# A change to a kernel

A Trainium2 kernel in raw Bass. Each change is traced through the code before it is run; then its result is given, and at the end why.

## The inputs

From the reference program:

~~~python
D_MODEL = 1024
BATCH = 1
SEQ = 512
DEPTH = 2
N_MIXERS = 2
N_RET_LAYERS = (DEPTH + 1) // 2
N_GDN_LAYERS = DEPTH // 2
RET_HEADS = 4
RET_QK_DIM = D_MODEL // RET_HEADS
RET_V_DIM = 2 * D_MODEL // RET_HEADS
RET_QK_W = RET_HEADS * RET_QK_DIM
RET_V_W = RET_HEADS * RET_V_DIM
RET_IN_W = 2 * RET_QK_W + 2 * RET_V_W
RET_CHUNK = 128
ROPE_BASE = 10000.0
GDN_HEADS = 8
GDN_K_DIM = D_MODEL // GDN_HEADS
GDN_V_DIM = D_MODEL // GDN_HEADS
GDN_QK_W = GDN_HEADS * GDN_K_DIM
GDN_V_W = GDN_HEADS * GDN_V_DIM
GDN_CONV_CH = 2 * GDN_QK_W + GDN_V_W
GDN_IN_W = GDN_CONV_CH + GDN_V_W + 2 * GDN_HEADS
GDN_CHUNK = 64
CONV_WIDTH = 4
D_FF = 4 * D_MODEL
EPS = 1e-6
kernel_name = "hybrid_retention_gated_deltanet_trunk"
_drawn_inputs = setup_inputs
def setup_inputs(seed: int = 0) -> dict:
    key = jax.random.key(seed)
    ks = jax.random.split(key, 16)
    nr, nd = N_RET_LAYERS, N_GDN_LAYERS
    nrm = jax.random.normal
    x = nrm(ks[0], (BATCH, SEQ, D_MODEL), jnp.float32)
    norm_gains = 1.0 + 0.02 * nrm(ks[1], (DEPTH, 4, D_MODEL), jnp.float32)
    ret_w_in = nrm(ks[2], (nr, D_MODEL, RET_IN_W), jnp.float32) * D_MODEL ** -0.5
    ret_gn_gain = 1.0 + 0.02 * nrm(ks[3], (nr, RET_V_W), jnp.float32)
    ret_w_out = nrm(ks[4], (nr, RET_V_W, D_MODEL), jnp.float32) * RET_V_W ** -0.5
    gdn_w_in = nrm(ks[5], (nd, D_MODEL, GDN_IN_W), jnp.float32) * D_MODEL ** -0.5
    gdn_conv_w = nrm(ks[6], (nd, CONV_WIDTH, GDN_CONV_CH), jnp.float32) * CONV_WIDTH ** -0.5
    gdn_a_log = jnp.log(jax.random.uniform(ks[7], (nd, GDN_HEADS), jnp.float32, 1.0, 16.0))
    dt = jnp.exp(jax.random.uniform(ks[8], (nd, GDN_HEADS), jnp.float32,
                                    float(np.log(1e-3)), float(np.log(1e-1))))
    gdn_dt_bias = dt + jnp.log(-jnp.expm1(-dt))
    gdn_norm_gain = 1.0 + 0.02 * nrm(ks[9], (nd, GDN_V_DIM), jnp.float32)
    gdn_w_out = nrm(ks[10], (nd, GDN_V_W, D_MODEL), jnp.float32) * GDN_V_W ** -0.5
    mlp_w_up = nrm(ks[11], (DEPTH, D_MODEL, D_FF), jnp.float32) * D_MODEL ** -0.5
    mlp_w_down = nrm(ks[12], (DEPTH, D_FF, D_MODEL), jnp.float32) * D_FF ** -0.5
    return {"x": x, "norm_gains": norm_gains,
            "ret_w_in": ret_w_in, "ret_gn_gain": ret_gn_gain, "ret_w_out": ret_w_out,
            "gdn_w_in": gdn_w_in, "gdn_conv_w": gdn_conv_w, "gdn_a_log": gdn_a_log,
            "gdn_dt_bias": gdn_dt_bias, "gdn_norm_gain": gdn_norm_gain, "gdn_w_out": gdn_w_out,
            "mlp_w_up": mlp_w_up, "mlp_w_down": mlp_w_down}
def setup_inputs(seed=0):
    import zlib
    import numpy as np
    out = dict(_drawn_inputs(seed))
    spreads = {}
    factors = {}
    for name, (base, spread) in spreads.items():
        noise = np.random.default_rng([zlib.crc32(name.encode()), seed]).standard_normal(out[name].shape)
        drawn = base * np.exp(spread * noise) if base else spread * noise
        out[name] = __import__('jax').numpy.asarray(drawn.astype(out[name].dtype))
    for name, factor in factors.items():
        out[name] = (out[name] * factor).astype(out[name].dtype)
    return out
~~~

## The kernel

This version passes the check below. Parts that the changes do not touch are left out, as marked.

~~~python
from contextlib import ExitStack
import numpy as np
import concourse.bass as bass
from concourse import mybir
F32 = mybir.dt.float32
F32R = mybir.dt.float32r
U8 = mybir.dt.uint8
BF16 = mybir.dt.bfloat16
ALU = mybir.AluOpType
ACT = mybir.ActivationFunctionType
AX = mybir.AxisListType
P = 128
D = 1024
T = 512
KT = D // P
TT = T // P
FF = 4 * D
EPS = 1e-6
RH, RQK, RV = 4, D // 4, 2 * D // 4
VT = 2 * D // P
GH = 8
GDN_IN = 4 * D + 2 * GH
CONV = 4
UNITS = GH * TT
BLOCK = 32
CK = 4
GC = 512
HALF_TILES = FF // 2 // P
def shape_constants():
    half = RQK // 2
    inv_freq = (np.float32(10000.0) ** (-np.arange(half, dtype=np.float32) / np.float32(half))).astype(np.float32)
    angle = (np.arange(T, dtype=np.float32)[None, :] * inv_freq[:, None]).astype(np.float32)
    rope = np.stack([np.cos(angle), np.sin(angle)], axis=1).astype(np.float32)
    gap = np.arange(T)[None, :] - np.arange(P)[:, None]
    log_gamma = np.log1p(-(2.0 ** (-5.0 - np.arange(RH, dtype=np.float64))))
    decay = np.where(gap[:, None, :] >= 0, np.exp(log_gamma[None, :, None] * np.maximum(gap, 0)[:, None, :]), 0.0)
    decay = (decay * RQK ** -0.5).astype(np.float32)
    row, col = np.arange(P)[:, None], np.arange(P)[None, :]
    square = np.stack([
        (row == col), (row <= col), np.ones((P, P)),
    ], axis=1).astype(np.float32)
    return {"rope": rope, "decay": decay, "square": square}
class Plan:
    def __init__(self, nc):
        self.nc = nc
        self.at = (nc.sbuf_base + 63) // 64 * 64
    def place(self, size):
        at, self.at = self.at, self.at + (size + 31) // 32 * 32
        assert self.at <= self.nc.sbuf_usable_end, (self.at, self.nc.sbuf_usable_end)
        return at
    def tile(self, name, shape, dtype, at=None):
        size = int(np.prod(shape[1:])) * {U8: 1, BF16: 2}.get(dtype, 4)
        if at is None:
            at = self.place(size)
        return self.nc.alloc_sbuf_tensor_at(name, list(shape), dtype, offset=at)
def hybrid_trunk(nc, x, norm_gains, ret_w_in, ret_gn_gain, ret_w_out, gdn_w_in, gdn_conv_w, gdn_a_log,
                 gdn_dt_bias, gdn_norm_gain, gdn_w_out, mlp_w_up, mlp_w_down, rope_c, decay_c, square_c,
                 out):
    plan = Plan(nc)
    KB = 1024
    square = plan.tile("square", [P, 3, P], F32)
    ident, tri, ones = (square[:, n, :] for n in range(3))
    dump_at = plan.place(2 * KB)
    dump = plan.tile("dump", [P, D], BF16, dump_at)
    stat = plan.tile("stat", [P, 12, TT], F32)
    plan.at = (plan.at + 511) // 512 * 512
    resid = plan.tile("resid", [P, TT, D], F32)
    act_at = plan.place(32 * KB)
    act_hi = plan.tile("act_hi", [P, KT, T], F32R, act_at)
    act_lo = plan.tile("act_lo", [P, KT, T], F32R, act_at + 16 * KB)
    w_raw = plan.tile("w_raw", [P, 2, CK, GC], F32)
    w_hi = plan.tile("w_hi", [P, 2, CK, GC], F32R)
    w_lo = plan.tile("w_lo", [P, 2, CK, GC], F32R)
    gains_at = plan.place(8 * KB)
    gains = plan.tile("gains", [P, 2, D], F32, gains_at)
    SS_MIX, ROOT_MIX, SS_RES, ROOT_RES, NEWTON, RSTD_MIX, RSTD_RES, EPS_COL, SS_HALF, HALF_EPS = \
        0, 1, 2, 3, 4, 7, 8, 9, 10, 11
    eps = stat[:, EPS_COL, 0:1]
    big_at = plan.place(0)
    def big(name, shape, dtype, kb):
        made = plan.tile(name, shape, dtype, big_at + int(kb * KB))
        size = int(np.prod(shape[1:])) * {U8: 1, BF16: 2}.get(dtype, 4)
        assert big_at + int(kb * KB) + size <= nc.sbuf_usable_end
        return made
    normed = big("normed", [P, 2, D], F32, 64)
    mix = big("mix", [P, TT, D], F32, 80)
    warm = big("warm", [P, P + T], BF16, 0)
    raw_side = [big(f"raw_side{n}", [P, CK, GC], F32, 80 + 8 * n) for n in range(2)]
    RAW = [w_raw[:, 0, :, :], w_raw[:, 1, :, :]] + [t[:, :, :] for t in raw_side]
    qk_t = big("qk_t", [P, 2 * KT, T], F32, 0)
    v_tm = big("v_tm", [P, TT, 2 * D], F32, 32)
    gate = big("gate", [P, TT, 2 * D], F32, 64)
    rope_tmp = big("rope_tmp", [P, 4, T], F32, 64)
    rope = big("rope", [P, 2, T], F32, 72)
    score = plan.tile("score", [P, 2, TT, T], F32, act_at)
    decay = plan.tile("decay", [P, RH, T], F32, act_at + 16 * KB)
    bn = plan.tile("bn", [P, RH * TT, 16], F32, act_at + 24 * KB)
    centred = plan.tile("centred", [P, 3, RV], F32, act_at + 26 * KB)
    BN_MEAN, BN_VAR, BN_ROOT, BN_NEWTON, BN_RSTD = 6, 7, 8, 9, 12
    y_hi = big("y_hi", [P, VT, T], F32R, 0)
    y_lo = big("y_lo", [P, VT, T], F32R, 32)
    hid_hi = big("hid_hi", [P, HALF_TILES, T], F32R, 0)
    hid_lo = big("hid_lo", [P, HALF_TILES, T], F32R, 32)
    relu = big("relu", [P, 4, T], F32, 64)
    side_hi = [big(f"side_hi{n}", [P, CK, GC], F32R, 8 * n) for n in range(4)]
    side_lo = [big(f"side_lo{n}", [P, CK, GC], F32R, 32 + 8 * n) for n in range(4)]
    HI = [w_hi[:, 0, :, :], w_hi[:, 1, :, :]] + [t[:, :, :] for t in side_hi]
    LO = [w_lo[:, 0, :, :], w_lo[:, 1, :, :]] + [t[:, :, :] for t in side_lo]
    TAIL_SLOTS = (0, 1, 0, 2)
    HEAD_SLOTS = [(0, 1, 4, 5), (0, 1, 3, 4), (0, 1, 3, 4), (0, 1, 4, 5)]
    relu_sq = big("relu_sq", [P, 4, T], F32, 72)
    gk = big("gk", [P, GH, T], F32, 0)
    gv = big("gv", [P, GH, T], F32, 16)
    gq = big("gq", [P, GH, T], F32, 32)
    gz = big("gz", [P, 2, TT, GC], F32, 48)
    neg_l_t = big("neg_l_t", [P, UNITS, P], F32, 64)
    k_tok = [plan.tile("k_tok0", [P, UNITS // 2, P], F32, gains_at), big("k_tok1", [P, UNITS // 2, P], F32, 64)]
    x_in = big("x_in", [P, GH, P], F32, 72)
    o_in = big("o_in", [P, GH, P], F32, 76)
    block_l = big("block_l", [P, BLOCK, BLOCK], F32, 56)
    block_tmp = big("block_tmp", [P, BLOCK, BLOCK], F32, 60)
    attn = big("attn", [P, UNITS, P], F32, 80)
    go_hi = big("go_hi", [P, KT, T], F32R, 0)
    go_lo = big("go_lo", [P, KT, T], F32R, 32)
    ba_hi = big("ba_hi", [P, KT, P], F32R, 32)
    ba_lo = big("ba_lo", [P, KT, P], F32R, 36)
    ba_t = big("ba_t", [P, T], F32, 56)
    ba_cols = big("ba_cols", [P, TT, 2 * GH], F32, 58)
    conv_rows = big("conv_rows", [CONV * 3 * KT, P], F32, 59)
    ba_raw = big("ba_raw", [P, KT, 2 * GH], F32, 96.25)
    col = big("col", [P, 13, UNITS], F32, 96.25)
    (BETA, G, NEG_GCUM, EXP_G, EXP_TOT, EXP_REST, SS_K, SS_Q, R_K, N_K, R_Q, S_U, S_V) = range(13)
    EXP_G_Q = SS_Q
    z_gain = big("z_gain", [P, P], F32, 97.875)
    conv_w = big("conv_w", [P, CONV, 3 * KT], F32, 98.875)
    head_rows = big("head_rows", [P, 4, GH], F32, 99.25)
    g_rows = big("g_rows", [UNITS, P], F32, 62)
    g_spread = nc.dram_tensor("g_spread", (UNITS, P), F32, kind="Internal").ap()
    ct = plan.tile("ct", [P, 16, UNITS], F32, dump_at)
    inv_t = plan.tile("inv_t", [P, UNITS, P], F32, act_at)
    upright = plan.tile("upright", [P, UNITS, BLOCK], F32, act_at + 16 * KB)
    half_prod = plan.tile("half_prod", [P, UNITS, BLOCK], F32, act_at + 20 * KB)
    pair = [plan.tile(f"pair{n}", [P, UNITS // 2, 2 * BLOCK], F32, act_at + (24 + 4 * n) * KB) for n in range(2)]
    states = [plan.tile(f"state{n}", [P, GH, P], F32, act_at + (16 + 12 * n) * KB) for n in range(2)]
    o_sq = plan.tile("o_sq", [P, GH, P], F32, act_at + 20 * KB)
    v_new = plan.tile("v_new", [P, GH, P], F32, act_at + 24 * KB)
    block_x = plan.tile("block_x", [P, BLOCK, BLOCK], F32, gains_at)
    squares = plan.tile("squares", [P, 2, TT, P], BF16, gains_at + 4 * KB)
    flipped = plan.tile("flipped", [P, UNITS, BLOCK], F32, gains_at + 4 * KB)
    on = plan.tile("on", [P, TT, 6, GH], F32, dump_at)
    tall = lambda b: b[:, :].rearrange("p (k t) -> p k t", k=4)
    count = [0, 0, 0]
    def take(groups, chunks):
        was = tuple(count)
        for n, more in enumerate((groups, groups * chunks, groups * (chunks - 1))):
            count[n] += more
        return was
    def take_mlp():
        return [(take(4, 2), take(2, 4)) for _ in range(2)]
    RET_QK, RET_V, RET_G, RET_OUT = take(4, 2), take(4, 2), take(4, 2), take(2, 4)
    MLP = [take_mlp()]
    GDN_K, GDN_V, GDN_Q, GDN_Z, GDN_OUT = (take(2, 2) for _ in range(5))
    MLP.append(take_mlp())
    CHUNKS = count[1]
    FIRST_CHUNK = [0, MLP[0][0][0][1], GDN_K[1], MLP[1][0][0][1]]
    NEXT_GROUP = [0, MLP[0][0][0][0], GDN_K[0], MLP[1][0][0][0], count[0]]
    GAIN_ROWS = [(None, (0, 0)), ((0, 1), (0, 2)), ((0, 3), (1, 0)), ((1, 1), (1, 2)), ((1, 3), None)]
    GAINS_LANDED = [16, 48, 80, 112, 128]
    with ExitStack() as ctx:
        bank = [ctx.enter_context(nc.psum_tensor(f"bank{n}", [P, T], F32)) for n in range(8)]
        sems = {}
        def sem(name):
            if name not in sems:
                sems[name] = ctx.enter_context(nc.semaphore(name))
            return sems[name]
        NEAR, FAR = slice(0, P // 2), slice(P // 2, P)
        QUARTERS = [slice(n * BLOCK, (n + 1) * BLOCK) for n in range(P // BLOCK)]
        Q_BANK = (2, 3, 4, 5, 6, 7, 4, 5)
        def batch_units(batch):
            return slice(batch * UNITS // 2, (batch + 1) * UNITS // 2)
        def small_cells(i):
            return slice(i * BLOCK, (i + 1) * BLOCK)
        def pair_cells(i):
            return slice(i * 2 * BLOCK, (i + 1) * 2 * BLOCK)
        def y_bank(n):
            return bank[n if n < 4 else 4 + n % 4]
        def turned(m, k):
            if m < 2:
                return bank[2 * m + k // 4][:, k % 4 * P:(k % 4 + 1) * P]
            return bank[k // 2][:, (2 + k % 2) * P:(3 + k % 2) * P]
        def turned_pieces(m):
            if m < 2:
                return [(4 * h, 4, tall(bank[2 * m + h])) for h in range(2)]
            return [(2 * q, 2, tall(bank[q])[:, 2:4, :]) for q in range(4)]
        class Chain:
            def __init__(self, eng, name):
                self.eng, self.sem, self.n = eng, sem(name), 0
            def link(self, ins):
                self.n += 1
                ins.then_inc(self.sem, 1)
                self.eng.wait_ge(self.sem, self.n)
        w_landed = [sem("w_landed0"), sem("w_landed1")]
        w_high = sem("w_high")
        w_ready = sem("w_ready")
        chunk_used = sem("chunk_used")
        bank_full = sem("bank_full")
        emptied = sem("emptied")
        block = ctx.enter_context(nc.Block())
        @block.sync
        def _(sp):
            def stream(start, groups, w, chunks, col0=0):
                c0 = start[1]
                rows = w.rearrange("(k p) n -> p k n", p=P)
                def load(g, j, cols):
                    if c0 or not isinstance(g, int):
                        sp.wait_ge(w_ready, g * (2 * chunks) + 2 * (c0 + j - 1))
                    sp.dma_start(w_raw[:, j % 2, :, :], rows[:, j * CK:(j + 1) * CK, cols])\
                        .then_inc(w_landed[j % 2], 16)
                if c0 == 0:
                    sp.dma_start(resid[:, 0, :], x[0, 0:P, :]).then_inc(sem("x_landed0"), 16)
                    sp.dma_start(gains[:, 1, :], norm_gains[0, 0, :].partition_broadcast(P))\
                        .then_inc(sem("gains_landed"), 16)
                    load(0, 0, slice(col0, col0 + GC))
                    load(0, 1, slice(col0, col0 + GC))
                    for m in (2, 3):
                        sp.dma_start(resid[:, m, :], x[0, m * P:(m + 1) * P, :]).then_inc(sem(f"x_landed{m}"), 16)
                    for j in range(2):
                        sp.dma_start(raw_side[j][:, :, :], rows[:, j * CK:(j + 1) * CK, GC:2 * GC])\
                            .then_inc(sem(f"side_landed{j}"), 16)
                    sp.wait_ge(sem("dve_low"), 1)
                with sp.Fori(0 if c0 else 2, groups) as g:
                    cols = bass.ds(sp.snap(g * GC + col0), GC)
                    for j in range(chunks):
                        load(g, j, cols)
            def stream_mlp(layer):
                for half, (up, down) in enumerate(MLP[layer]):
                    stream(up, 4, mlp_w_up[layer], 2, half * FF // 2)
                    stream(down, 2, mlp_w_down[layer, half * FF // 2:(half + 1) * FF // 2, :], 4)
            stream(RET_QK, 12, ret_w_in[0], 2)
            stream(RET_OUT, 2, ret_w_out[0], 4)
            sp.dma_start(ba_raw[:, :, :], gdn_w_in[0].rearrange("(k p) n -> p k n", p=P)[:, :, 4 * D:GDN_IN])\
                .then_inc(sem("ba_landed"), 16)
            stream_mlp(0)
            for start, first in ((GDN_K, D), (GDN_V, 2 * D), (GDN_Q, 0), (GDN_Z, 3 * D)):
                stream(start, 2, gdn_w_in[0], 2, first)
            stream(GDN_OUT, 2, gdn_w_out[0], 2)
            stream_mlp(1)
            for m in range(TT):
                sp.wait_ge(sem("residual_low"), m + 1)
                sp.dma_start(out[0, m * P:(m + 1) * P, 0:GC], resid[:, m, 0:GC]).then_inc(sem("stored"), 16)
                sp.wait_ge(sem("residual_done"), 3 * TT + m + 1)
                sp.dma_start(out[0, m * P:(m + 1) * P, GC:D], resid[:, m, GC:D]).then_inc(sem("stored"), 16)
            sp.wait_ge(sem("stored"), 16 * 2 * TT)
        @block.gpsimd
        def _(pool):
            def low_part(raw, before, slot, pieces=1):
                for half in range(2):
                    pool.wait_ge(w_high, before + (half + 1))
                    for n in range(pieces):
                        k = half * CK // 2 + n
                        kt = slice(k, k + CK // 2 // pieces)
                        done = nc.gpsimd.tensor_tensor(LO[slot][:, kt, :], RAW[raw][:, kt, :],
                                                       HI[slot][:, kt, :].bitcast(F32), ALU.subtract)
                    done.then_inc(w_ready, 1)
            def low_parts(first, last):
                with pool.Fori(first // 2, last // 2) as i:
                    for s in range(2):
                        low_part(s, i * 4 + 2 * s, s)
            def low_side(c, slot, pieces=1):
                low_part(c if c < 4 else c % 2, 2 * c, slot, pieces)
            def low_head(b):
                c = FIRST_CHUNK[b]
                for j in (0, 1, 2, 3):
                    low_side(c + j, HEAD_SLOTS[b][j])
            def norm_share(b):
                for m in range(2):
                    pool.wait_ge(sem("residual_done"), TT * (b - 1) + m + 1)
                    pool.wait_ge(sem("acts_transposed"), TT * (b - 1) + m + 3)
                    pool.wait_ge(sem("gains_landed"), GAINS_LANDED[b])
                    share = normed[:, m, GC:2 * GC]
                    nc.gpsimd.tensor_tensor(share, resid[:, m, GC:2 * GC], gains[:, 1, GC:2 * GC], ALU.mult)\
                        .then_inc(sem("share_gained"), 1)
            pool.memset(warm[:, :], 0.0).then_inc(sem("warm_cleared"), 1)
            low_side(0, 0)
            pool.wait_ge(w_high, 4)
            second = slice(CK // 2, CK)
            nc.gpsimd.tensor_tensor(LO[1][:, second, :], RAW[1][:, second, :], HI[1][:, second, :].bitcast(F32),
                                    ALU.subtract).then_inc(w_ready, 2)
            for j in (2, 3):
                low_side(j, HEAD_SLOTS[0][j])
            low_parts(4, RET_OUT[1] + 2)
            for n in range(RH * TT):
                h, m = n // TT, n % TT
                pool.wait_ge(sem("y_centred"), n + 1)
                y = gate[:, m, h * RV:(h + 1) * RV]
                nc.gpsimd.tensor_tensor(y, y, centred[:, n % 3, :], ALU.mult).then_inc(sem("y_gated"), 1)
            low_parts(RET_OUT[1] + 2, FIRST_CHUNK[1] - 2)
            low_side(FIRST_CHUNK[1] - 2, TAIL_SLOTS[2])
            low_side(FIRST_CHUNK[1] - 1, TAIL_SLOTS[3])
            norm_share(1)
            low_head(1)
            low_parts(FIRST_CHUNK[1] + 4, FIRST_CHUNK[2] - 2)
            low_side(FIRST_CHUNK[2] - 2, TAIL_SLOTS[2])
            low_side(FIRST_CHUNK[2] - 1, TAIL_SLOTS[3])
            norm_share(2)
            low_side(GDN_K[1], 0)
            low_side(GDN_K[1] + 1, 1)
            pool.wait_ge(bank_full, 4 * GDN_K[0])
            pool.memset(ba_hi[:, :, :].bitcast(F32), 0.0)
            pool.memset(ba_lo[:, :, :].bitcast(F32), 0.0).then_inc(sem("ba_cleared"), 1)
            low_side(GDN_K[1] + 2, HEAD_SLOTS[2][2])
            low_side(GDN_K[1] + 3, HEAD_SLOTS[2][3])
            low_parts(GDN_K[1] + 4, GDN_Q[1])
            def bound(h):
                pool.wait_ge(sem("tri_exped"), h + 1)
                units = attn[:, h * TT:(h + 1) * TT, :]
                nc.gpsimd.affine_select(units, units, [[0, TT], [1, P]], ALU.is_ge, 0.0, base=0, channel_multiplier=-1)                    .then_inc(sem("decay_made"), 1)
            for n in range(4):
                bound(2 * n)
                bound(2 * n + 1)
                low_side(GDN_Q[1] + n, n % 2)
            for c in range(GDN_Z[1], GDN_OUT[1]):
                low_side(c, c % 2, 2)
            pool.wait_ge(chunk_used, GDN_Z[2] + 2)
            pool.memset(inv_t[:, batch_units(0), :], 0.0).then_inc(sem("inv_t_cleared"), 1)
            pool.wait_ge(bank_full, 4 * GDN_OUT[0])
            pool.memset(inv_t[:, batch_units(1), :], 0.0).then_inc(sem("inv_t_cleared"), 1)
            pool.wait_ge(sem("inv_t_cleared"), 2)
            pool.wait_ge(sem("blocks_flipped"), 2)
            for batch in range(2):
                pool.memset(pair[batch][QUARTERS[0], :, BLOCK:2 * BLOCK], 0.0).then_inc(sem("pair_seeded"), 1)
                pool.wait_ge(sem("pair_seeded"), 3 * batch + 1)
                for i in range(2):
                    nc.gpsimd.tensor_copy(pair[batch][QUARTERS[i], :, small_cells(i)],
                                          upright[QUARTERS[i], batch_units(batch), :]).then_inc(sem("pair_seeded"), 1)
                pool.wait_ge(sem("pair_seeded"), 3 * batch + 3)
            for q in QUARTERS:
                nc.gpsimd.tensor_copy(inv_t[q, batch_units(1), q], flipped[q, batch_units(1), :])\
                    .then_inc(sem("late_seeded"), 1)
            pool.wait_ge(sem("late_seeded"), 4)
            low_part(0, 2 * GDN_OUT[1], 0)
            pool.wait_ge(emptied, 4 * GDN_OUT[0])
            for p in range(2):
# ... lines 344 to 367 left out
        def _(pe):
            def three(dst, sta_hi, sta_lo, mov_hi, mov_lo, first, last):
                pe.matmul(dst, sta_hi, mov_hi, start=first, stop=False)
                pe.matmul(dst, sta_hi, mov_lo, start=False, stop=False)
                return pe.matmul(dst, sta_lo, mov_hi, start=False, stop=last)
            def part(c, j, parity, chunks, m, features_out, a_hi, a_lo, tokens=slice(0, T), fresh=False, slot=None,
# ... lines 374 to 376 left out
                dst = bank[4 * parity + m][:, tokens] if features_out else bank[4 * parity + m][:, :]
                for kt in range(CK):
                    if fresh and kt % (CK // 2) == 0:
                        pe.wait_ge(w_ready, c * 2 + (2 * j + 1 + kt // (CK // 2)))
                    if halfway and kt == CK // 2:
                        halfway()
                    k = j * CK + kt
                    ends = (k == 0, k == chunks * CK - 1)
                    if features_out:
                        done = three(dst, hi[:, kt, mm], lo[:, kt, mm], a_hi[:, k, tokens], a_lo[:, k, tokens], *ends)
# ... lines 387 to 389 left out
            def group(c, parity, chunks, features_out, a_hi, a_lo, aside={}, tiles=None, ahead=None):
                for j in range(chunks):
                    if tiles is not None:
                        pe.wait_ge(tiles[0], tiles[1] + CK * (j + 1))
                    for m in range(4):
                        if ahead and j == 0:
# ... lines 396 to 431 left out
                def one(m, j):
                    done = part(c, j, 1, 4, m, False, a_hi, a_lo, fresh=m == 0, slot=TAIL_SLOTS[j])
                    if j == 3:
                        done.then_inc(bank_full, 1)
                    elif m == 3:
                        done.then_inc(chunk_used, 1)
# ... lines 438 to 458 left out
                def pair(i):
                    group(i * (2 * chunks) + c0, 0, chunks, features_out, a_hi, a_lo)
                    if g0 or i:
                        pe.wait_ge(emptied, i * 8 + 4 * g0)
                    group(i * (2 * chunks) + (c0 + chunks), 1, chunks, features_out, a_hi, a_lo)
# ... lines 464 to 472 left out
            def warm_up(n):
                for _ in range(n):
                    pe.matmul(bank[7][:, :], warm[:, 0:P], warm[:, P:P + T], start=True, stop=True)
            def first_chunk(tokens):
                hi, lo = HI[0], LO[0]
                for m in range(4):
                    mm = slice(m * P, (m + 1) * P)
                    for kt in range(CK):
                        if m == 0 and kt % (CK // 2) == 0:
                            pe.wait_ge(w_high, kt // (CK // 2) + 1)
                        pe.matmul(bank[m][:, tokens], hi[:, kt, mm], act_hi[:, kt, tokens], start=kt == 0, stop=False)
                        pe.matmul(bank[m][:, tokens], hi[:, kt, mm], act_lo[:, kt, tokens], start=False, stop=False)
                for m in range(4):
                    mm = slice(m * P, (m + 1) * P)
                    for kt in range(CK):
                        if m == 0 and kt % (CK // 2) == 0:
                            pe.wait_ge(w_ready, kt // (CK // 2) + 1)
                        pe.matmul(bank[m][:, tokens], lo[:, kt, mm], act_hi[:, kt, tokens], start=False, stop=False)
            def begin(b, between=None, within=None):
# ... lines 492 to 528 left out
            def rest(start, n):
                g0, c0, _ = start
                for i in range(2, n):
                    pe.wait_ge(emptied, 4 * (g0 + i - 1))
                    group(c0 + 2 * i, i % 2, 2, True, act_hi, act_lo)
# ... lines 534 to 600 left out
            def unit(t, u):
                return t[:, u // TT, u % TT * P:(u % TT + 1) * P]
# ... lines 603 to 615 left out
            def turn(src, h, b, done):
                for n in range(TT):
                    last = pe.transpose(bank[b][:, n * P:(n + 1) * P], src[:, h, n * P:(n + 1) * P], ident)
                last.then_inc(sem(done), 1)
# ... lines 620 to 628 left out
            def turn_q(first):
                pe.wait_ge(emptied, 4 * GDN_Z[0])
                pe.wait_ge(sem("silued"), 2 * GH + first + 4)
                for i in range(4):
                    if first:
                        pe.wait_ge(sem("kq_squared"), GH + i + 1)
                    turn(gq, first + i, 4 + i, "kq_turned")
            def turn_v(first):
                pe.wait_ge(emptied, 4 * (GDN_Q[0] + 1))
                pe.wait_ge(sem("silued"), GH + first + 4)
                for i in range(4):
                    if first:
                        pe.wait_ge(sem("v_turned_out"), i + 1)
                    turn(gv, first + i, i, "v_turned")
            def sum_g():
                pe.wait_ge(sem("g_made"), 1)
                pe.wait_ge(sem("kq_squared"), 4)
                pe.matmul(bank[7][:, 0:UNITS], tri, col[:, G, :], start=True, stop=True)
                pe.matmul(bank[7][:, UNITS:2 * UNITS], ones, col[:, G, :], start=True, stop=True)
                pe.matmul(bank[7][0:UNITS, P:2 * P], col[:, G, :], tri, start=True, stop=True)\
                    .then_inc(sem("g_summed"), 1)
            def products(h, b, other):
                for n in range(TT):
                    done = pe.matmul(bank[b][:, n * P:(n + 1) * P], gk[:, h, n * P:(n + 1) * P],
                                     other[:, h, n * P:(n + 1) * P], start=True, stop=True)
                return done
            def q_products(first, last):
                for h in range(first, last):
                    if h >= 6:
                        pe.wait_ge(sem("unit_scaled"), h - 3)
                    elif h >= 2:
                        pe.wait_ge(emptied, 4 * (GDN_OUT[0] - 1) + h - 1)
                    products(h, Q_BANK[h], gq).then_inc(sem("unit_prods"), 1)
# ... lines 662 to 689 left out
                def small_gone():
                    pe.wait_ge(sem("small_out"), 3)
# ... lines 692 to 704 left out
                def units_in(batch):
                    return range(batch * UNITS // 2, (batch + 1) * UNITS // 2)
# ... lines 707 to 752 left out
                def turn_keys(first):
                    if first:
                        pe.wait_ge(sem("unit_scaled"), GH)
                    for r in range(4):
                        if not first:
                            pe.wait_ge(sem("k_faded"), r + 1)
                        turn(gk, first + r, 4 + r, "k_turned")
# ... lines 760 to 778 left out
                def cols(r):
                    return slice(r * P, (r + 1) * P)
# ... lines 781 to 882 left out
        def _(act):
            chain = Chain(act, "act_step")
            def high(raw, slot=None):
                for half in range(2):
                    kt = slice(half * CK // 2, (half + 1) * CK // 2)
                    act.activation(HI[raw if slot is None else slot][:, kt, :], RAW[raw][:, kt, :], ACT.Copy)\
                        .then_inc(w_high, 1)
            def split_half(c, slot, half):
                act.wait_ge(w_landed[c % 2], 16 * (c // 2))
                kt = slice(half * CK // 2, (half + 1) * CK // 2)
                act.activation(HI[slot][:, kt, :], w_raw[:, c % 2, kt, :], ACT.Copy).then_inc(w_high, 1)
            def split_one(c, slot):
                if c in (2, 3):
                    act.wait_ge(sem(f"side_landed{c - 2}"), 16)
                else:
                    act.wait_ge(w_landed[c % 2], 16 * max(c // 2, 1))
                high(c if c < 4 else c % 2, slot)
# ... lines 900 to 909 left out
            def empty(start, i, p, m, dst, func=ACT.Copy):
                act.wait_ge(bank_full, i * 4 + (4 * start[0] + m + 1))
                act.activation(dst, bank[4 * p + m][:, :], func).then_inc(emptied, 1)
            def load_gains(b):
                for n, row in enumerate(GAIN_ROWS[b]):
                    if row is not None:
                        act.dma_start(gains[:, n, :], norm_gains[row[0], row[1], :].partition_broadcast(P))\
                            .then_inc(sem("gains_landed"), 16)
            def root(m, ss, to, bias, done):
                act.activation(stat[:, to, m:m + 1], stat[:, ss, m:m + 1], ACT.Sqrt, scale=1.0 / D, bias=bias)\
                    .then_inc(sem(done), 1)
            def sum_squares(src, m, where):
                chain.link(act.activation(dump[:, 0:src.shape[-1]], src, ACT.Square, accum_out=stat[:, where, m:m + 1]))
            def tail_splits(start):
                g0, c0, u0 = start
                act.wait_ge(chunk_used, u0 + 3 + 1)
                split_one(c0 + 4 + 2, TAIL_SLOTS[2])
                split_one(c0 + 4 + 3, TAIL_SLOTS[3])
            def half_squares(b):
                for m in range(TT):
                    act.wait_ge(emptied, 4 * (NEXT_GROUP[b] - 2) + m + 1)
                    act.activation(dump[:, 0:GC], mix[:, m, 0:GC], ACT.Square, accum_out=stat[:, SS_HALF, m:m + 1])\
                        .then_inc(sem("half_squared"), 1)
                    act.wait_ge(sem("half_squared"), TT * (b - 1) + m + 1)
            def mix_root(b, m):
                if b == 0:
                    return
                if b % 2:
                    act.wait_ge(bank_full, 4 * (NEXT_GROUP[b] - 1) + m + 1)
                    act.activation(dump[:, 0:GC], bank[4 + m][:, :], ACT.Square, accum_out=stat[:, SS_MIX, m:m + 1])\
                        .then_inc(sem("bank_squared"), 1)
                    act.wait_ge(sem("bank_squared"), TT * (b // 2) + m + 1)
                else:
                    act.wait_ge(emptied, 4 * (NEXT_GROUP[b] - 1) + m + 1)
                    sum_squares(mix[:, m, GC:2 * GC], m, SS_MIX)
                act.wait_ge(sem("half_eps_made"), TT * b)
                root(m, SS_MIX, ROOT_MIX, stat[:, HALF_EPS, m:m + 1], "mix_rooted")
            def resid_root(b, m):
                if b:
                    act.wait_ge(sem("residual_done"), TT * (b - 1) + m + 1)
                else:
                    act.wait_ge(sem(f"x_landed{m}"), 16)
                sum_squares(resid[:, m, :], m, SS_RES)
                root(m, SS_RES, ROOT_RES, eps, "resid_rooted")
            def norm_share(b, m):
                act.wait_ge(sem("share_gained"), 2 * (b - 1) + m + 1)
                act.wait_ge(sem("rstd_made"), TT * b + m + 1)
                share = normed[:, m, GC:2 * GC]
                act.activation(share, share, ACT.Copy, scale=stat[:, RSTD_RES, m:m + 1])\
                    .then_inc(sem("normed_share"), 1)
            def high_acts(b, m):
                act.wait_ge(sem("acts_transposed"), TT * b + m + 1)
                for first, n, src in turned_pieces(m):
                    done = act.activation(act_hi[:, first:first + n, m * P:(m + 1) * P], src, ACT.Copy)
                    if (first + n) % 4 == 0:
                        done.then_inc(sem("act_high"), 1)
            def head_splits(b, first, last):
                c = FIRST_CHUNK[b]
                for j in range(first, last):
                    split_one(c + j, HEAD_SLOTS[b][j])
            def third_split(start):
                g0, c0, u0 = start
                act.wait_ge(chunk_used, u0 + 1)
                split_one(c0 + 4, 0)
            def norms_of_last_mlp(ready):
                c, slots = FIRST_CHUNK[3], HEAD_SLOTS[3]
                mix_root(3, 0)
                mix_root(3, 1)
                resid_root(3, 0)
                act.wait_ge(chunk_used, ready)
                split_half(c, slots[0], 0)
                resid_root(3, 1)
                norm_share(3, 0)
                norm_share(3, 1)
                high_acts(3, 0)
                split_half(c, slots[0], 1)
                high_acts(3, 1)
                mix_root(3, 2)
                act.wait_ge(bank_full, 4 * NEXT_GROUP[3])
                head_splits(3, 1, 2)
                mix_root(3, 3)
                resid_root(3, 2)
                head_splits(3, 2, 3)
                resid_root(3, 3)
                head_splits(3, 3, 4)
                high_acts(3, 2)
                high_acts(3, 3)
            def norms(b, ready):
                if b == 3:
                    norms_of_last_mlp(ready)
                    return
                mix_root(b, 0)
                mix_root(b, 1)
                resid_root(b, 0)
                if b:
                    norm_share(b, 0)
                resid_root(b, 1)
                if b:
                    norm_share(b, 1)
                    act.wait_ge(chunk_used, ready)
                if b:
                    head_splits(b, 0, 1)
                    high_acts(b, 0)
                    high_acts(b, 1)
                else:
                    act.wait_ge(w_landed[0], 16)
                    for m in range(2):
                        high_acts(0, m)
                        kt = slice(m * CK // 2, (m + 1) * CK // 2)
                        act.activation(HI[0][:, kt, :], w_raw[:, 0, kt, :], ACT.Copy).then_inc(w_high, 1)
                mix_root(b, 2)
                head_splits(b, 1, 2)
                mix_root(b, 3)
                resid_root(b, 2)
                if b == 2:
                    act.wait_ge(bank_full, 4 * NEXT_GROUP[b])
                head_splits(b, 2, 3)
                resid_root(b, 3)
                head_splits(b, 3, 4)
                high_acts(b, 2)
                high_acts(b, 3)
            act.dma_start(resid[:, 1, :], x[0, P:2 * P, :]).then_inc(sem("x_landed1"), 16)
            act.dma_start(square[:, :, :], square_c).then_inc(sem("const_landed"), 16)
            act.wait_ge(sem("eps_set"), 1)
            chain.link(act.activation(stat[:, ROOT_MIX, 0:1], eps, ACT.Sqrt))
            norms(0, 0)
            act.dma_start(rope[:, :, :], rope_c).then_inc(sem("rope_landed"), 16)
            act.wait_ge(sem("normed"), TT)
            act.dma_start(gains[:, :, :].rearrange("p a n -> p (a n)"), ret_gn_gain[0].partition_broadcast(P))\
                .then_inc(sem("gn_gain_landed"), 16)
            third_split(RET_QK)
            for i in range(4):
                if i == 1:
                    act.wait_ge(bank_full, 4)
                    split_one(5, 1)
                elif i:
                    splits(RET_QK, i, 2, first=2 if i == 2 else 1)
                for m in range(4):
                    empty(RET_QK, i, i % 2, m, qk_t[:, 4 * i + m, :])
            with act.Fori(0, 2) as i2:
                for p in range(2):
                    i = i2 * 2 + p
                    splits(RET_V, i, 2)
                    for m in range(4):
                        empty(RET_V, i, p, m, v_tm[:, m, bass.ds(i * GC, GC)])
            act.wait_ge(sem("roped"), KT)
            for i in range(4):
                splits(RET_G, i, 2)
                if i == 3:
                    act.dma_start(decay[:, :, :], decay_c).then_inc(sem("decay_landed"), 16)
                for m in range(4):
                    empty(RET_G, i, i % 2, m, gate[:, m, i * GC:(i + 1) * GC], ACT.Silu)
            act.wait_ge(sem("gate_gained"), 4 * TT)
            load_gains(1)
            splits(RET_OUT, 0, 4, last=1)
            def centre(n):
                act.wait_ge(sem("varied"), n + 1)
                act.activation(bn[:, n, BN_ROOT:BN_ROOT + 1], bn[:, n, BN_VAR:BN_VAR + 1], ACT.Sqrt, bias=eps)\
                    .then_inc(sem("gn_rooted"), 1)
                if n >= 3:
                    act.wait_ge(sem("y_gated"), n - 2)
                act.activation(centred[:, n % 3, :], bank[4 + n % TT][:, :], ACT.Identity, scale=-1.0,
                               bias=bn[:, n, BN_MEAN:BN_MEAN + 1]).then_inc(sem("y_centred"), 1)
            def scale_y(n):
                h, m = n // TT, n % TT
                act.wait_ge(sem("gn_inverted"), n + 1)
                act.wait_ge(sem("y_gated"), n + 1)
                y = gate[:, m, h * RV:(h + 1) * RV]
                act.activation(y, y, ACT.Copy, scale=bn[:, n, BN_RSTD:BN_RSTD + 1]).then_inc(sem("y_scaled"), 1)
            def high_y(first, last):
                for n in range(first, last):
                    h, m = n // TT, n % TT
                    act.wait_ge(sem("y_transposed"), n + 1)
                    act.activation(y_hi[:, 4 * h:4 * h + 4, m * P:(m + 1) * P], tall(y_bank(n)), ACT.Copy)\
                        .then_inc(sem("y_high"), 1)
            for n in range(RH * TT + 1):
                if n < RH * TT:
                    centre(n)
                if n:
                    scale_y(n - 1)
                if n == RH * TT - 2:
                    high_y(0, 4)
            high_y(4, RH * TT)
            splits(RET_OUT, 0, 4, first=2)
            splits(RET_OUT, 1, 4, last=1)
            half_squares(1)
            tail_splits(RET_OUT)
            norms(1, RET_OUT[2] + 3 + 3)
            def mlp(layer):
                def up_group(i, p):
                    if half or isinstance(i, int) and i > 2:
                        splits(up, i, 2)
                    elif i == 1:
                        act.wait_ge(bank_full, 4 * up[0] + 4)
                        split_one(up[1] + 5, 1)
                    elif i == 2:
                        splits(up, i, 2, first=2)
                    for m in range(4):
                        empty(up, i, p, m, relu[:, m, :], ACT.Relu)
                    act.wait_ge(sem("squared"), i * 4 + (HALF_TILES * (2 * layer + half) + 4))
                for half, (up, down) in enumerate(MLP[layer]):
                    if half:
                        with act.Fori(0, 2) as i2:
                            for p in range(2):
                                up_group(i2 * 2 + p, p)
                    else:
                        third_split(up)
                        for i in range(4):
                            up_group(i, i % 2)
                    splits(down, 0, 4)
                    if half == 0:
                        for m in range(TT):
                            empty(down, 0, 0, m, mix[:, m, 0:GC])
                        splits(down, 1, 4)
                        for m in range(TT):
                            empty(down, 1, 1, m, mix[:, m, GC:2 * GC])
                splits(down, 1, 4, last=1)
                half_squares(2 * layer + 2)
                tail_splits(down)
                if layer:
                    for m in range(TT):
                        mix_root(4, m)
                else:
                    norms(2, down[2] + 3 + 3)
            act.wait_ge(sem("normed"), 2 * TT)
            act.wait_ge(sem("normed_share"), 2)
            load_gains(2)
            mlp(0)
            act.dma_start(conv_rows[:, :], gdn_conv_w[0].rearrange("j (k p) -> (j k) p", p=P))\
                .then_inc(sem("conv_rows_landed"), 16)
            act.dma_start(z_gain[:, :], gdn_norm_gain[0].partition_broadcast(P)).then_inc(sem("rows_landed"), 16)
            act.dma_start(head_rows[:, 0, :], gdn_dt_bias[0].partition_broadcast(P)).then_inc(sem("rows_landed"), 16)
            act.dma_start(head_rows[:, 1, :], gdn_a_log[0].partition_broadcast(P)).then_inc(sem("rows_landed"), 16)
            act.wait_ge(sem("ba_cleared"), 1)
            act.wait_ge(sem("ba_landed"), 16)
            act.activation(ba_hi[:, :, 0:2 * GH], ba_raw[:, :, :], ACT.Copy).then_inc(sem("ba_high"), 1)
            act.wait_ge(sem("ba_full"), 1)
            for half in range(2):
                act.activation(ba_t[:, 2 * half * P:2 * (half + 1) * P], bank[4 + half][:, 2 * P:T], ACT.Copy)\
                    .then_inc(sem("ba_out"), 1)
            order = [(GDN_K, gk, KT), (GDN_V, gv, 2 * KT), (GDN_Q, gq, 0)]
            def begin_taps(gi, m):
                start, dest, tile0 = order[gi // 2]
                p = gi % 2
                act.wait_ge(bank_full, 4 * (start[0] + p) + m + 1)
                act.activation(dest[:, 4 * p + m, :], bank[4 * p + m][:, :], ACT.Copy,
                               scale=conv_w[:, CONV - 1, tile0 + 4 * p + m:tile0 + 4 * p + m + 1])\
                    .then_inc(sem("taps_begun"), 1)
            def silu(gi):
                for m in range(4):
                    act.wait_ge(emptied, 4 * (order[gi // 2][0][0] + gi % 2) + m + 1)
                    t = order[gi // 2][1][:, gi % 2 * 4 + m, :]
                    act.activation(t, t, ACT.Silu).then_inc(sem("silued"), 1)
# ... lines 1163 to 1179 left out
            def take_diagonal():
                act.wait_ge(sem("triangled"), GH)
                for i in range(P // BLOCK):
                    q = slice(i * BLOCK, (i + 1) * BLOCK)
                    done = act.activation(block_tmp[q, :, :], neg_l_t[q, :, q], ACT.Copy)
                done.then_inc(sem("diagonal_taken"), 1)
# ... lines 1186 to 1269 left out
            def small_halves_out(batch):
                for k in range(2):
                    far = QUARTERS[2 * k + 1]
                    act.wait_ge(sem("half_made"), 2 * batch + k + 1)
                    act.activation(half_prod[far, batch_units(batch), :],
                                   bank[2 * batch + k][far, :].rearrange("p (u c) -> p u c", c=BLOCK), ACT.Copy)\
                        .then_inc(sem("half_out"), 1)
            def wide_halves_out(batch):
                for k in range(2):
                    act.wait_ge(sem("half_made"), 4 + 2 * batch + k + 1)
                    act.activation(pair[batch][FAR, 2 * TT * k:2 * TT * (k + 1), :],
                                   bank[2 * batch + k][FAR, :].rearrange("p (u c) -> p u c", c=2 * BLOCK), ACT.Copy)\
                        .then_inc(sem("half_out"), 1)
            def upright_join(batch):
                act.wait_ge(sem("upright_made"), batch + 1)
                act.activation(pair[batch][QUARTERS[1], :, 0:BLOCK],
                               bank[2 * batch][QUARTERS[1], :].rearrange("p (u c) -> p u c", c=BLOCK), ACT.Copy)\
                    .then_inc(sem("upright_joined"), 1)
            def seed(first):
                act.wait_ge(sem("inv_t_cleared"), 1)
                for q in QUARTERS[first:first + 2]:
                    act.activation(inv_t[q, batch_units(0), q], flipped[q, batch_units(0), :], ACT.Copy)\
                        .then_inc(sem("seeded"), 1)
# ... lines 1293 to 1302 left out
            def high_out(n):
                act.wait_ge(sem("o_turned"), n + 1)
                for half in range(2):
                    act.activation(go_hi[:, 4 * half:4 * half + 4, n * P:(n + 1) * P], tall(bank[4 + half]),
                                   ACT.Copy).then_inc(sem("o_high"), 1)
# ... lines 1308 to 1318 left out
            def scaled_heads(dst, b, q, n, column, done):
                for r in range(4):
                    h = 4 * q + r
                    u = h * TT + n
                    last = act.activation(dst[:, h, :], bank[b][:, r * P:(r + 1) * P], ACT.Copy,
                                          scale=col[:, column, u:u + 1])
                last.then_inc(sem(done), 1)
# ... lines 1326 to 1351 left out
        def _(dve):
# ... lines 1353 to 1366 left out
            def col_of(n, m):
                return stat[:, n, m:m + 1]
# ... lines 1369 to 1390 left out
            def mix_rstd(b, m):
                dve.wait_ge(sem("mix_rooted"), TT * (b - 1) + m + 1)
                link(inv_root(col_of(SS_MIX, m), col_of(ROOT_MIX, m), lambda n: col_of(NEWTON + n, m),
                              col_of(RSTD_MIX, m), 1.0 / D, col_of(HALF_EPS, m)))
            def add_mix(b, m):
# ... lines 1396 to 1398 left out
                if b % 2 == 0:
                    link(dve.tensor_tensor(mix[:, m, high], mix[:, m, high], gains[:, 0, high], ALU.mult))
                dve.scalar_tensor_tensor(resid[:, m, :], mix[:, m, :], col_of(RSTD_MIX, m), resid[:, m, :],
                                         ALU.mult, ALU.add).then_inc(sem("residual_done"), 1)
            def norm_tile(b, m):
# ... lines 1404 to 1415 left out
                cols = slice(0, GC if b and m < 2 else D)
                dve.scalar_tensor_tensor(normed[:, m % 2, cols], resid[:, m, cols], col_of(RSTD_RES, m),
                                         gains[:, 1, cols], ALU.mult, ALU.mult).then_inc(sem("normed"), 1)
            def last_tile(m):
# ... lines 1420 to 1425 left out
                dve.wait_ge(sem("half_gained"), TT * 4)
                dve.scalar_tensor_tensor(resid[:, m, low], mix[:, m, low], col_of(RSTD_MIX, m), resid[:, m, low],
                                         ALU.mult, ALU.add).then_inc(sem("residual_low"), 1)
                dve.scalar_tensor_tensor(resid[:, m, high], gained, col_of(RSTD_MIX, m), resid[:, m, high],
                                         ALU.mult, ALU.add).then_inc(sem("residual_done"), 1)
            def low_acts(b, m):
# ... lines 1432 to 1438 left out
            def norms(b, more=False):
# ... lines 1440 to 1459 left out
                if b == 0:
                    first = slice(0, CK // 2)
                    dve.wait_ge(w_high, 3)
                    dve.tensor_tensor(LO[1][:, first, :], RAW[1][:, first, :], HI[1][:, first, :].bitcast(F32),
# ... lines 1464 to 1497 left out
            def decayed(h):
                for i in range(TT):
                    dve.wait_ge(sem("scored"), TT * h + i + 1)
                    if h >= 2:
                        dve.wait_ge(sem("attended"), TT * (h - 1))
                    dve.tensor_tensor(score[:, h % 2, i, i * P:T], bank[i][:, 0:T - i * P],
                                      decay[:, h, 0:T - i * P], ALU.mult).then_inc(sem("decayed"), 1)
            def inverted(n):
                dve.wait_ge(sem("gn_rooted"), n + 1)
                inv_root(bn[:, n, BN_VAR:BN_VAR + 1], bn[:, n, BN_ROOT:BN_ROOT + 1],
                         lambda t: bn[:, n, BN_NEWTON + t:BN_NEWTON + t + 1], bn[:, n, BN_RSTD:BN_RSTD + 1], sign=-1)\
                    .then_inc(sem("gn_inverted"), 1)
# ... lines 1510 to 1541 left out
                                .then_inc(sem("hid_high"), 1)
                            dve.wait_ge(sem("hid_high"), i * 4 + (base + m + 1))
# ... lines 1544 to 1552 left out
            def by_unit(t, first):
                return t[:, :, first:first + GH].rearrange("p n h -> p h n")
            def units_of(c):
                return c.rearrange("p (h n) -> p h n", n=TT)
            def spread(row):
                return row.rearrange("p (h o) -> p h o", o=1).broadcast_to([P, GH, TT])
# ... lines 1559 to 1565 left out
            def columns_between():
                dve.wait_ge(sem("cols_b"), 2)
                dve.tensor_scalar(ct[:, 5, :], ct[:, 3, :], 1.0, None, ALU.add).then_inc(sem("cols_c"), 1)
                dve.wait_ge(sem("cols_c"), 1)
# ... lines 1570 to 1585 left out
            def over(c, n=P):
                return c.rearrange("p (k o) -> p k o", o=1).broadcast_to([P, c.shape[-1], n])
            def column(c, u):
                return col[:, c, u:u + 1]
# ... lines 1590 to 1602 left out
            def g_sums():
                dve.wait_ge(sem("g_sums_read"), 1)
                link(dve.tensor_scalar(col[:, NEG_GCUM, :], bank[7][:, 0:UNITS], -1.0, None, ALU.mult))
                link(dve.tensor_tensor(ct[:, 7, :], bank[7][:, UNITS:2 * UNITS], col[:, NEG_GCUM, :], ALU.add))
                dve.sem_inc(sem("rest_made"), 1)
                dve.sem_inc(sem("g_sums_read"), 1)
# ... lines 1609 to 1621 left out
            def q_sums():
                dve.wait_ge(sem("kq_squared"), 2 * GH)
                link(dve.tensor_scalar(ct[:, 1, :], col[:, SS_Q, :], EPS, None, ALU.add))
                dve.sem_inc(sem("kq_x_made"), 1)
            def q_columns():
                dve.wait_ge(sem("kq_rooted"), 2)
                link(inv_root(col[:, SS_Q, :], ct[:, 3, :], lambda n: ct[:, 9 + n, :], ct[:, 12, :]))
                link(dve.tensor_scalar(col[:, R_Q, :], ct[:, 12, :], float(P) ** -0.5, None, ALU.mult))
                dve.tensor_tensor(col[:, EXP_G_Q, :], col[:, R_Q, :], col[:, EXP_G, :], ALU.mult).then_inc(sem("cols_q"), 1)
# ... lines 1631 to 1648 left out
            def take_blocks():
                dve.memset(block_x[:, :, :], 0.0)
                dve.wait_ge(sem("diagonal_taken"), 1)
                link(dve.transpose(block_l[:, :, :], block_tmp[:, :, :].rearrange("s u c -> s c u")))
                flat = block_x[:, :, :].rearrange("p r c -> p (r c)")
                link(dve.memset(flat[:, 0:BLOCK * BLOCK:BLOCK + 1], 1.0))
# ... lines 1655 to 1720 left out
            def some(c, q, n):
                return per_unit[c][:, 4 * q:4 * q + 4, n:n + 1].broadcast_to([P, 4, P])
            def outputs(n):
                dve.wait_ge(sem("o_rooted"), n + 1)
                inv_root(on[:, n, 0, :], on[:, n, 1, :], lambda t: on[:, n, 2 + t, :], on[:, n, 5, :], 1.0 / P)\
                    .then_inc(sem("o_rstd"), 1)
            def low_out(n):
                for half in range(2):
                    dve.wait_ge(sem("o_high"), 2 * n + half + 1)
                    where = (slice(None), slice(4 * half, 4 * half + 4), slice(n * P, (n + 1) * P))
                    dve.tensor_tensor(go_lo[where], tall(bank[4 + half]), go_hi[where].bitcast(F32), ALU.subtract)\
                        .then_inc(sem("o_low"), 1)
# ... lines 1733 to 1790 left out
_INS = ["x", "norm_gains", "ret_w_in", "ret_gn_gain", "ret_w_out", "gdn_w_in", "gdn_conv_w", "gdn_a_log",
        "gdn_dt_bias", "gdn_norm_gain", "gdn_w_out", "mlp_w_up", "mlp_w_down"]
def kernel(**inputs):
# ... lines 1794 to 1798 left out
    for name, a in {**given, **shape_constants()}.items():
        arrays[f"in_{name}_dram"] = a
        args.append(nc.dram_tensor(f"in_{name}_dram", a.shape, mybir.dt.from_np(a.dtype), kind="ExternalInput").ap())
    out = nc.dram_tensor("out_dram", (1, T, D), F32, kind="ExternalOutput").ap()
# ... lines 1803 to 1806 left out
~~~

## The check

Each version is built for the chip and then run in the instruction-level simulator with its race detector on. The run must end, and the outputs must be finite and agree with the reference within bounds. A version can fail by a data race, a semaphore race, a deadlock, NaN or inf, wrong values, a read of memory that it has not written, or a refusal by the build. The simulator fills memory that was never written with NaN and refuses most reads of bytes that still belong to an earlier tile. The race detector takes semaphore waits and drains, with what follows from them, as order. Queue order serves between TensorE's matmuls and transposes, except in the row-tile case below; on another engine it does not order a compute instruction's write after an earlier compute instruction's read, whatever the distance. It also counts as data races, when nothing orders them, two engines on one PSUM bank and 32-partition quadrant, reads included; two matmuls from different row tiles of one tiling mode into one bank and quadrant; and two Pool instructions in which different Q7 cores both read or both write the same 16 partitions, the cores being counted from each operand's start partition. A wait on an engine's compute instruction covers its earlier compute instructions. Most reads of SBUF or PSUM bytes last written under another tensor's name are refused, padding included.

## Change 1, to the kernel above

~~~diff
--- before.py
+++ after.py
@@ -76,6 +76,8 @@
     SS_MIX, ROOT_MIX, SS_RES, ROOT_RES, NEWTON, RSTD_MIX, RSTD_RES, EPS_COL, SS_HALF, HALF_EPS = \
         0, 1, 2, 3, 4, 7, 8, 9, 10, 11
     eps = stat[:, EPS_COL, 0:1]
+    side_pad = 512 / KB
+    plan.at += 512
     big_at = plan.place(0)
     def big(name, shape, dtype, kb):
         made = plan.tile(name, shape, dtype, big_at + int(kb * KB))
@@ -102,8 +104,12 @@
     hid_hi = big("hid_hi", [P, HALF_TILES, T], F32R, 0)
     hid_lo = big("hid_lo", [P, HALF_TILES, T], F32R, 32)
     relu = big("relu", [P, 4, T], F32, 64)
-    side_hi = [big(f"side_hi{n}", [P, CK, GC], F32R, 8 * n) for n in range(4)]
-    side_lo = [big(f"side_lo{n}", [P, CK, GC], F32R, 32 + 8 * n) for n in range(4)]
+    HEAD_SHIFT = 320 / KB
+    side_hi = [big("side_hi0", [P, CK, GC], F32R, -side_pad)]
+    side_lo = [big("side_lo0", [P, CK, GC], F32R, 72)]
+    for n in range(1, 4):
+        side_hi.append(big(f"side_hi{n}", [P, CK, GC], F32R, 8 * n - HEAD_SHIFT))
+        side_lo.append(big(f"side_lo{n}", [P, CK, GC], F32R, 32 + 8 * n - HEAD_SHIFT))
     HI = [w_hi[:, 0, :, :], w_hi[:, 1, :, :]] + [t[:, :, :] for t in side_hi]
     LO = [w_lo[:, 0, :, :], w_lo[:, 1, :, :]] + [t[:, :, :] for t in side_lo]
     TAIL_SLOTS = (0, 1, 0, 2)
~~~

### Trace

1. The diff, hunk by hunk.
   - Hunk 1 sets `side_pad = 0.5` (KB) and adds 512 bytes to `plan.at`, so `big_at` and every `big` tile move up by 512.
   - Hunk 2a moves `side_hi0` (slot 2) to bytes -512..7680 relative to `big_at`, and `side_lo0` from 32 KB to 72 KB (73728..81920).
   - Hunk 2b moves slots 3, 4, 5 down by 320 bytes. The hi parts are now 7872..16064, 16064..24256 and 24256..32448. The lo parts are 40640..48832, 48832..57024 and 57024..65216.
   - Engines, dtypes, shapes, semaphores and PSUM banks are unchanged.

2. Space. The placed tiles before `big_at` are `square` 1536, dump 2048 and `stat` 192, making 3776, rounded to 4096 if the base is at most 320. Then come 16+32+16+16+16+8 KB = 106496, and the new 512: 111104. The last big tile, `head_rows`, ends at 101632+128 = 101760. The total is 212864 against 208 KB = 212992. The Trainium skill gives about 208 KB usable, so this fits by 128 bytes at a zero base; the exact base and end are not printed.

3. Does `side_hi0` at -512 reach `gains`? `gains` ends at `big_at - 512`, exactly where slot 2 begins. Slot 2 ends at 7680 and slot 3 starts at 7872, so they are disjoint.

4. Does `side_lo0` at 72..80 KB hit live data? Slot 2 serves only `TAIL_SLOTS[3]`.
   - In the RET_OUT tail the bytes are `gate[:, 1, :]`, whose products have already become `y_hi`/`y_lo` for the matmuls. `act.wait_ge(chunk_used, u0 + 3 + 1)` puts the split, and through `w_high` Pool's write, behind a chunk of the last group.
   - In the MLP tails the bytes are `relu_sq`, already consumed into `hid_*`.
   - `normed` ends at 72 KB and `mix` begins at 80 KB. Both stay clear.

5. Head 0 uses slots 4 and 5. Slot 4 hi covers the last 320 bytes of qk_t tile 7 (14336..16384). ACT writes that tile as i = 1, m = 3 behind `bank_full` 8, when both head groups are finished. This closes on `act.wait_ge(bank_full, i * 4 + (4 * start[0] + m + 1))`.

6. Head 3 also uses slots 4 and 5. Slot 4 now enters go_hi tile 7 and, at 48832..49152, go_lo tile 7. `head_splits(3, 2, 3)` follows `act.wait_ge(bank_full, 4 * NEXT_GROUP[3])`, so GDN_OUT has stopped reading.

7. Head 1 uses slots (0, 1, 3, 4), so chunk 2, which is chunk 0 of group 1, sits in slot 3.
   - Filling: ACT waits `chunk_used` RET_OUT[2]+6. Chunks 0 to 2 of the last group have finished, and y tiles 3 to 11 are free. Slot 4 stops at 24256, below tile 12 at 24576. Filling is sound.
   - Reading: `hid_hi` tile n takes 2048 bytes, so tile 3 is 6144..8192. Slot 3 starts at 7872. Bytes 7872..8192 are `HI[3][:, 0, 0:80]`, the stationary operand of group 1, m = 0, kt = 0. The same holds for hid_lo tile 3 (38912..40960) against LO[3] from 40640.

8. Is the write of hid tile 3 ordered after that PE read? ACT does `empty(up, 0, 0, 3, relu[:, 3, :], ACT.Relu)` after `bank_full` reaches 4*up[0]+4, that is, group 0's fourth bank. DVE then squares and writes hid tile 3, incrementing `hid_high`. Group 1 announces itself by the next four `bank_full` increments, which are awaited only by i = 1. `act.wait_ge(bank_full, 4 * up[0] + 4); split_one(up[1] + 5, 1)` frees only slots of group 0. Thus the printed waits on that path do not cover group 1's reads of slot 3. The old map had tiles 0..3 end at 8192, exactly where slot 3 began. `begin` and DVE's waits there are partly left out; only an order running all of group 1's chunk 0 before group 0's last bank, or an unseen wait, would close this.

9. Head 2 again uses slot 3.
   - `begin_taps(0, 3)` writes gk tile 3 (6144..8192) after group 0's `bank_full`, with the same 320-byte overlap against group 1's weights.
   - Further, `ba_lo` occupies 36864..40960. Pool clears it, signals `ba_cleared`, then runs `low_side(GDN_K[1] + 2, HEAD_SLOTS[2][2])`, which writes LO[3] from 40640. That lands in `ba_lo[:, 7, 48:128]`. The PE reads of `ba_lo` are left out; full-width reads would meet foreign bytes or an unordered write.
   - `ba_t` at 57344 is clear of slot 4 lo, which ends at 57024.

10. Weighing. The pad and the relocated slot 2 hold up. The 320-byte shift pushes slot 3 into tile 3 of `hid_hi`, `hid_lo`, `gk` and into `ba_lo`. The earliest is in the first MLP: DVE writes hid tile 3 while group 1's matmuls on the same bytes are not ordered before it. The simulator would probably execute that early read before the write, so stale values are less likely than a race report. The `ba_lo` collision comes later. The forecast is a data race.

Verdict before the run: it fails with a data race (chance of passing: 10 in 100).

### Result

The version failed with a data race.

~~~text
RaceCondition: Single-core race (core 0)
WRITE(hid_hi_75) without proper synchronization with prior op READ(side_hi1_80) which is PE instruction #2251, but this WRITE is only synchronized with PE instructions through #2249.
Prior Instruction I-2921 :  PE Matmult out=[dt.float32@bank4_set+256:[[512, 128], [1, 256]]] in=[dt.float32r@act_lo_54_set+256:[[4096, 128], [1, 256]], dt.float32r@side_hi1_80_set:[[2048, 128], [1, 128]]] start_tensor_calc=False stop_tensor_calc=False tile_size=(128, 128) tile_position=(0, 0) 
Current Instruction I-10483 : DVE TensorCopy out=[dt.float32r@hid_hi_75_set:R[DVE_tmp_10488][[8192, 128], [1, 512]]] in=[dt.float32@relu_sq_86_set+1536:[[2048, 128], [1, 512]]]  update:S[hid_high]++1
~~~

## Trying a fix

Steps 7 and 8 found it: DVE writes hid tile 3 from `relu_sq+1536`, covered through PE #2249, while #2251 reads `side_hi1` for `bank4`. Slot 3 must start at 8192; slots 4 and 5 abut it, so the shift must vanish throughout, clearing step 9's `ba_lo` and `gk` too.

~~~diff
--- before.py
+++ after.py
@@ -105,5 +105,5 @@
     hid_lo = big("hid_lo", [P, HALF_TILES, T], F32R, 32)
     relu = big("relu", [P, 4, T], F32, 64)
-    HEAD_SHIFT = 320 / KB
+    HEAD_SHIFT = 0
     side_hi = [big("side_hi0", [P, CK, GC], F32R, -side_pad)]
     side_lo = [big("side_lo0", [P, CK, GC], F32R, 72)]
~~~

Slot 3 again starts at 8192 and 40960, where tile 3 of `hid_hi`, `hid_lo` and `gk`, and `ba_lo`, end. Slots 3 to 5 stay disjoint. The pad and the moved slot 2 remain: its parts lie at -512..7680 and 72..80 KB, and serve only the tails. No count or space total changes. The remaining risk is a hidden tail fault at 72 KB, where `gate` and `relu_sq` appear consumed by then, so a pass is likely. Chance of passing: 93 in 100.

The patched version passed the check.

The run confirms that `HEAD_SHIFT = 0` cures the fault in the simulator; the patched version was not run on a chip. The pad and the relocated slot 2 stay; the 320-byte shift is given up. "must vanish throughout" holds only while the overlaid tiles stay put and no wait is added: ordering the write of tile 3 after group 1's reads of the shared bytes would also have cured the reported race. That slot 2's tails are safe at 72 KB rested partly on left-out lines. The `ba_lo` and `gk` overlaps go by the same line, untested alone.

## Why change 1 failed

The deciding rule is the check's: semaphore waits and drains, and what follows from them, order two engines. Before the change no wait was needed here, because the tile ended where the slot began; tile 4, the next one, waits on group 1's `bank_full`. The Trainium skill calls unsynchronised access to one memory a real hazard; harm on a chip is unsettled (not run).

The trace in hindsight. The forecast of a data race was right. Step 8 decided it, with step 7 supplying the overlap. The message confirms the engine pair, the tile and the group 1 matmul.

Step 8 rested on left-out parts of `begin` and of DVE's waits; the message settles that no unseen wait covers the read. Its last sentence asks for more than is needed: by step 7 only group 1's matmuls of m = 0, kt = 0 read the shared bytes, so not all of chunk 0 would have to run before group 0's last bank. Step 9's overlaps on `gk` and `ba_lo` are not in the message, and whether left-out lines order those accesses stays open.

The space sum in step 2 recounts to 212864, and the patched version, which keeps the pad, passed.

To carry over. When a reused buffer is moved, list the tiles that its new bytes overlay, those at its edges included. Check in both directions that each later write of shared bytes is ordered, directly or through other waits, after the earlier reads and writes of those bytes.
